# A change to a kernel

A Trainium2 kernel in raw Bass. Each change is traced through the code before it is run; then its result is given, and at the end why.

## The inputs

From the reference program:

~~~python
D_MODEL = 1024
BATCH = 1
SEQ = 256
DEPTH = 2
HEAD_DIM = 64
A_HEADS = D_MODEL // (4 * HEAD_DIM)
B_HEADS = D_MODEL // (2 * HEAD_DIM)
C_HEADS = D_MODEL // HEAD_DIM
A_QK = A_HEADS * 2 * HEAD_DIM
A_VW = A_HEADS * 2 * HEAD_DIM
B_W = B_HEADS * HEAD_DIM
C_W = C_HEADS * HEAD_DIM
EVEN_SPLITS = (A_QK, 2 * A_QK, 2 * A_QK + A_VW, 2 * A_QK + A_VW + B_W,
               2 * A_QK + A_VW + 2 * B_W, 2 * A_QK + A_VW + 3 * B_W)
EVEN_IN = 2 * A_QK + A_VW + 3 * B_W + B_HEADS
EVEN_OUT = A_VW + B_W
N_GROUPS = 4
N_EXPERTS = 8
TOP_K = 2
D_EXPERT = D_MODEL // 2
ROPE_THETA = 10000.0
Q_BLOCK = 128
RMS_EPS = 1e-6
FORGET_BIAS = 3.0
MAX_POS_OFFSET = 1024
kernel_name = 'hybrid_diff_fox_stickbreak_hmoe'
_drawn_inputs = setup_inputs
def setup_inputs(seed: int = 0) -> dict:
    key = jax.random.key(seed)
    ks = jax.random.split(key, 32)
    f32 = jnp.float32
    def nrm(k, shape, s):
        return jax.random.normal(k, shape, f32) * s
    n_even = (DEPTH + 1) // 2
    n_odd = DEPTH // 2
    D = D_MODEL
    positions = (jnp.arange(SEQ, dtype=jnp.int32)[None, :]
                 + jax.random.randint(ks[2], (BATCH, 1), 0, MAX_POS_OFFSET, dtype=jnp.int32))
    return {
        'x': nrm(ks[0], (BATCH, SEQ, D), 1.0),
        'c': nrm(ks[1], (BATCH, D), 1.0),
        'positions': positions,
        'mod_w': nrm(ks[3], (DEPTH, D, 6 * D), 0.5 * D ** -0.5),
        'mod_b': nrm(ks[4], (DEPTH, 6 * D), 0.02),
        'norm1_g': 1.0 + nrm(ks[5], (DEPTH, D), 0.02),
        'norm2_g': 1.0 + nrm(ks[6], (DEPTH, D), 0.02),
        'ev_w_in': nrm(ks[7], (n_even, D, EVEN_IN), D ** -0.5),
        'ev_b_f': FORGET_BIAS + nrm(ks[8], (n_even, B_HEADS), 0.5),
        'ev_qn_a': 1.0 + nrm(ks[9], (n_even, HEAD_DIM), 0.02),
        'ev_kn_a': 1.0 + nrm(ks[10], (n_even, HEAD_DIM), 0.02),
        'ev_lam': nrm(ks[11], (n_even, 4, HEAD_DIM), 0.1),
        'ev_subln_g': 1.0 + nrm(ks[12], (n_even, 2 * HEAD_DIM), 0.02),
        'ev_qn_b': 1.0 + nrm(ks[13], (n_even, HEAD_DIM), 0.02),
        'ev_kn_b': 1.0 + nrm(ks[14], (n_even, HEAD_DIM), 0.02),
        'ev_w_out': nrm(ks[15], (n_even, EVEN_OUT, D), EVEN_OUT ** -0.5),
        'od_w_in': nrm(ks[16], (n_odd, D, 3 * C_W), D ** -0.5),
        'od_w_out': nrm(ks[17], (n_odd, C_W, D), C_W ** -0.5),
        'moe_w_gr': nrm(ks[18], (DEPTH, D, N_GROUPS), D ** -0.5),
        'moe_b_gr': nrm(ks[19], (DEPTH, N_GROUPS), 0.01),
        'moe_w_er': nrm(ks[20], (DEPTH, N_GROUPS, D, N_EXPERTS), D ** -0.5),
        'moe_b_er': nrm(ks[21], (DEPTH, N_GROUPS, N_EXPERTS), 0.01),
        'moe_w1': nrm(ks[22], (DEPTH, N_GROUPS, N_EXPERTS, D, D_EXPERT), D ** -0.5),
        'moe_w3': nrm(ks[23], (DEPTH, N_GROUPS, N_EXPERTS, D, D_EXPERT), D ** -0.5),
        'moe_w2': nrm(ks[24], (DEPTH, N_GROUPS, N_EXPERTS, D_EXPERT, D), D_EXPERT ** -0.5),
    }
def setup_inputs(seed=0):
    import zlib
    import numpy as np
    out = dict(_drawn_inputs(seed))
    spreads = {}
    factors = {'norm1_g': 6.726,
     'norm2_g': 3.399,
     'ev_qn_a': 8.0,
     'ev_kn_a': 8.0,
     'ev_lam': 2.701,
     'ev_subln_g': 8.0,
     'ev_qn_b': 8.0,
     'ev_kn_b': 8.0,
     'moe_b_gr': 8.0,
     'moe_b_er': 6.251}
    for name, (base, spread) in spreads.items():
        noise = np.random.default_rng([zlib.crc32(name.encode()), seed]).standard_normal(out[name].shape)
        drawn = base * np.exp(spread * noise) if base else spread * noise
        out[name] = __import__('jax').numpy.asarray(drawn.astype(out[name].dtype))
    for name, factor in factors.items():
        out[name] = (out[name] * factor).astype(out[name].dtype)
    return out
~~~

## The kernel

This version passes the check below. Parts that the changes do not touch are left out, as marked.

~~~python
import math
from contextlib import ExitStack
import numpy as np
import concourse.bass as bass
from concourse import mybir
ALU = mybir.AluOpType
ACT = mybir.ActivationFunctionType
F32 = mybir.dt.float32
I32 = mybir.dt.int32
AX_X = mybir.AxisListType.X
P = 128
D = 1024
T = 256
TT = T // P
KC = D // P
DEPTH = 2
HD = 64
NHH = 16
# ... lines 19 to 27 left out
COL = 512
RING = 6
IN_UNITS = 6
OUT_UNITS = D // COL
FIRST, GATE1, SECOND, GATE2, NEXT, HIGH = range(6)
# ... lines 33 to 54 left out
LATE_SUMS_BANK = 5
# ... lines 56 to 67 left out
ROUTER_LOADS_AT = 15
ALONE_AT = (3, 1)
APART_AT = (4, 4)
# ... lines 71 to 77 stand in the diff
HT_STEPS = 6
O_SQUARE_AT = 11
COPY_FIRST_FROM = 10
# ... lines 81 to 86 left out
ATT = P + T
SCALE = HD ** -0.5
# ... lines 89 to 141 left out
        self.eng, self.sem, self.n, self.more = eng, sem, 0, 0
    def link(self, ins):
        self.n += 1
        ins.then_inc(self.sem, 1)
        self.eng.wait_ge(self.sem, self.n + self.more)
class Machine:
    pass
def allocate(nc, ctx):
# ... lines 150 to 152 left out
    def sem(name):
        return ctx.enter_context(nc.semaphore(name))
    m.bank = [ctx.enter_context(nc.psum_tensor(f"bank{i}", [P, COL], F32)) for i in range(8)]
# ... lines 156 to 164 left out
    m.hT = m.tokens[:, TT * D:TT * D + KC * T].rearrange("p (k t) -> p k t", k=KC)
# ... lines 166 to 194 left out
    m.raw = [m.work[:, i * COL:(i + 1) * COL] for i in range(2)]
# ... lines 196 to 198 left out
    m.first_b = [m.tmp, m.tmp2]
    m.first_g = m.normed[0][0:KC, 0:P]
    spare = [m.att[:, 2 * D + LOGITS * i:2 * D + LOGITS * (i + 1)] for i in range(2)]
# ... lines 202 to 207 stand in the diff
    m.ident = sb("ident", [P, P])
    m.upper = sb("upper", [P, P])
    m.above = sb("above", [P, P])
    m.ones = sb("ones", [P, T])
# ... lines 212 to 214 left out
    m.causal = sb("causal", [P, ATT])
    m.carry = m.causal
    m.strict = sb("strict", [P, ATT])
    m.iota = sb("iota", [P, T])
    m.iota_i = m.raw[0][:, 0:T].bitcast(I32)
# ... lines 220 to 234 left out
    m.f_part = m.h[:, 1, 2 * T:3 * T]
# ... lines 236 to 238 left out
    m.row_sum = sb("row_sum", [P, NHH, TT])
    m.row_inv = sb("row_inv", [P, NHH, TT])
# ... lines 241 to 254 left out
    m.ring_full = [sem(f"ring_full{i}") for i in range(EXPERT_SLOTS)]
    m.alone_full = sem("alone_full")
    m.low_full = [sem(f"low_full{i}") for i in range(2)]
    m.last_full = sem("last_full")
    m.apart_full = sem("apart_full")
    m.lead_full = sem("lead_full")
    m.ring_used = sem("ring_used")
    m.mod_used = sem("mod_used")
    m.got = {n: sem(f"got_{n}") for n in ("x", "c", "small", "mod_cols", "late_cols", "gate_b", "router")}
    m.stored = sem("stored")
# ... lines 265 to 278 stand in the diff
        for path in ("first", "more"):
            if l and path == "first":
                m.moe[l, path] = m.moe[0, path]
                continue
            m.moe[l, path] = {n: sem(f"{n}_{path}{l}") for n in (
                "sel_made", "gate_made", "gathered", "seated_dve", "seated_act", "silu_done", "hid_ready", "turned", "turned_copied",
                "y_half", "y_copied")}
# ... lines 286 to 292 stand in the diff
    if path == "first":
        eng.wait_ge(m.ring_used, l * (LAYER_UNITS - EXPERT_UNITS) + PE_UNITS[l] + units + QUAD_UNITS * n)
    else:
        eng.wait_ge(m.moe[l, path]["used"], units + QUAD_UNITS * n)
# ... lines 297 to 315 left out
def program_sync(sp, m, a, out):
# ... lines 317 to 354 left out
    for l in range(DEPTH):
# ... lines 356 to 392 left out
        for i in range(PAIR_UNITS):
# ... lines 394 to 405 left out
            if i == ALONE_AT[l]:
                sp.wait_ge(m.s["sums_added"], l + 1)
                sp.wait_ge(m.s["row_made"], 4 * l + 2)
                alone_load(l)
            if i == APART_AT[l]:
                sp.wait_ge(m.s["pv_done"], 12 + 16 * l)
# ... lines 412 to 416 left out
        s = m.moe[l, "more"]
        sp.wait_ge(m.s["over_ready"], l + 1)
        with sp.If(sp.value_load(m.over_i[0:1, 1:2]) > 0):
            sp.wait_ge(m.ring_used, g0 + PAIR_UNITS * LAST_PAIR)
            with sp.Fori(1, ROUNDS) as r:
                with sp.Fori(0, QUADS) as quad:
                    n = (r - 1) * QUADS + quad
                    for u in range(QUAD_UNITS):
                        if u >= RING:
                            sp.wait_ge(s["used"], QUAD_UNITS * n + u - RING + 1)
# ... lines 427 to 433 stand in the diff
    rows = out.rearrange("b (t p) d -> p (b t) d", p=P)
    for i in range(OUT_UNITS * TT):
        half, t = divmod(i, TT)
        cols = slice(half * COL, (half + 1) * COL)
        sp.wait_ge(m.s["y1_ready" if t else "y_ready"], half + 1)
# ... lines 439 to 441 left out
def program_pool(pool, m):
    done, step = m.s["consts"], m.pool_step
    def mask(tile, pattern, mult, op, fill, base=0):
        return pool.affine_select(out=tile, in_=tile, compare_op=op, fill=fill, base=base,
                                  pattern=pattern, channel_multiplier=mult)
    pool.memset(m.eps[:, :], EPS).then_inc(m.s["eps_ready"], 1)
    pool.memset(m.ident[:, :], 0.0).then_inc(step, 1)
    for i in range(2):
        pool.memset(m.first_b[i][:, :], 0.0).then_inc(m.s["first_b_clear"], 1)
    pool.memset(m.ones[:, :], 1.0).then_inc(done, 1)
    pool.wait_ge(step, 1)
    mask(m.ident[:, :], [[-1, P]], 1, ALU.not_equal, 1.0).then_inc(done, 1)
# ... lines 454 to 457 left out
    pool.memset(m.f_wide[:, :, :], 0.0).then_inc(m.s["f_clear"], 1)
    pool.memset(m.gate_b[:, :], 0.0).then_inc(m.s["gate_b_clear"], 1)
# ... lines 460 to 466 left out
    for lo in (0, 2 * P):
# ... lines 468 to 473 left out
    for b in range(4):
        ins = mask(m.pick[:, b % 2, :], [[0, P]], 1, ALU.not_equal, 1.0, base=-32 * b)
# ... lines 476 to 493 left out
    for lo, base in ((0, -1), (P, P - 1), (2 * P, -1)):
# ... lines 495 to 504 left out
    for half in range(2):
# ... lines 506 to 539 left out
    lo, second = MOD_ROWS[group][0], int(group == SECOND)
# ... lines 541 to 549 left out
def program_tensor(pe, m):
    s, bank = m.s, m.bank
# ... lines 552 to 555 left out
    def mod_products(l, group, e):
# ... lines 557 to 559 left out
        if group == GATE2 and e == 0 and l == 0:
            pe.wait_ge(s["cols_ready"], 2)
        elif group == GATE2 and e == 0:
            pe.wait_ge(s["proj_copied"], TT * IN_UNITS * (l + 1))
# ... lines 564 to 572 left out
    def turn_gains():
        pe.wait_ge(m.got["mod_cols"], 16 * FIRST_LOADS)
        pe.transpose(bank[3][:, 2 * KC:3 * KC], m.first_g, m.ident[0:KC, 0:KC]).then_inc(s["low_made"], 1)
    def first_cols(half):
        pe.wait_ge(s["part_ready" if half else "low_part"], 1)
        b = bank[first_bank(half)]
        for k in range(4):
            last = pe.matmul(b[:, 2 * k:2 * k + 2], m.part[:, k * P:(k + 1) * P], m.pick[:, :, 0],
                             start=True, stop=True, skip_group_check=True)
        last.then_inc(s["cols_made" if half else "low_made"], 1)
    def keep_clock(b, n):
        for i in range(n):
            pe.matmul(bank[b][:, 0:T], m.ones[:, 0:P], m.ones[:, :], start=True, stop=True, skip_group_check=True)
# ... lines 586 to 593 stand in the diff
                             start=True, stop=True, skip_group_check=True, tile_position=(0, 32 * j))
        last.then_inc(s["sums_added"], 1)
    def mod_cols(l, group):
        b = bank[cols_bank(l, group)]
        pe.wait_ge(s["part_ready"], PARTS[l][group])
        for k in range(KC):
            for half in range(2):
                last = pe.matmul(b[64 * half:64 * half + 64, 2 * k:2 * k + 2], m.part[:, 64 * k:64 * k + 64],
                                 m.hot[:, half:4:2], start=True, stop=True, skip_group_check=True,
                                 tile_position=(0, 64 * half))
        last.then_inc(s["cols_made"], 1)
    def mod_row(l, group, half):
        by_dve = l == 1 and group == GATE1
        if by_dve:
            pe.wait_ge(s["gates_summed"], 1)
        else:
            pe.wait_ge(s["part_ready"], PARTS[l][group])
        if group == GATE1 and half == 1:
            pe.wait_ge(s["row_ready"], 4 * l + 1)
        picked, rows = (m.ones[:, 0:P], m.gate_sum[:, half * COL:(half + 1) * COL]) if by_dve else (m.pick[:, half, :], m.part[:, :])
        pe.matmul(bank[row_bank(group, half)][:, :], picked, rows, start=True, stop=True).then_inc(s["row_made"], 1)
    def turn_tokens(n):
        for t in range(TT):
            pe.wait_ge(s["h1_ready" if t else "h0_ready"], n // 2 + 1)
            for k in range(KC):
                rows = m.h[:, t, k:D:KC] if n else m.h[:, t, k * P:(k + 1) * P]
                last = pe.transpose(turned_at(bank, n, k, t), rows, m.ident[:, :])
            last.then_inc(s["hT_turned"], 1)
    def products(b, t, w, ks, cols=COL):
        for k in ks:
            last = pe.matmul(bank[b][:, 0:cols], m.hT[:, k, t * P:(t + 1) * P], w[:, k, :],
                             start=(k == 0), stop=(k == KC - 1))
        return last
    def forget_gates():
        pe.wait_ge(m.got["small"], 16 * SMALL_LOADS)
        for k in range(KC):
# ... lines 630 to 642 stand in the diff
        pe.matmul(bank[7][:, 16:24], m.upper[:, :], f0, start=True, stop=True)
        pe.matmul(bank[7][:, 24:32], m.ones[:, 0:P], f0, start=True, stop=False)
        pe.matmul(bank[7][:, 24:32], m.upper[:, :], f1, start=False, stop=True)
# ... lines 646 to 652 stand in the diff
        done = TT * IN_UNITS * l
        if l == 0 and i < LOW_ITEMS and 0 in parts:
            pe.wait_ge(m.low_full[u], 16)
        if parts[-1 if l == 0 and i < LOW_ITEMS else 0] == (l == 0 and i < LOW_ITEMS):
            full(l, IN_AT[l][u])
        if 0 in parts:
            if i >= EARLY_ITEMS + 2:
                pe.wait_ge(s["proj_copied"], done + i - 1)
            elif i >= 4:
                pe.wait_ge(s["proj_copied"], done + i - 3)
# ... lines 663 to 671 left out
        if 1 in parts:
            last.then_inc(s["proj_done"] if half == 0 else m.ring_used, 1)
    def turn_qk(j):
        pe.wait_ge(s["qk_normed"], j + 1)
        if j >= 4:
            pe.wait_ge(s["qk_copied"], j)
# ... lines 678 to 707 left out
    def scores(l, hh):
# ... lines 709 to 714 left out
        if hh == 8:
            pe.wait_ge(s["proj_copied"], TT * IN_UNITS * l + EARLY_ITEMS + 4)
            if l == 0:
                pe.wait_ge(s["qk_copied"], 8)
                pe.wait_ge(s["cum_copied"], 2)
                pe.wait_ge(s["rows_ready"], 2)
        if hh >= 2:
            pe.wait_ge(s["sc_moved"] if l == 0 else s["sb_arg"], hh)
        last = {}
        for t, lo, n in ((0, 0, P), (1, P, T)):
# ... lines 725 to 728 left out
            for half in range(2 if fox else 0):
                rows = slice(64 * half, 64 * half + 64)
                last[half] = pe.matmul(bank[half][:, lo:lo + n], m.head_row[rows, hh - 8 + half, :],
                                       m.cum_k[rows, 0:n], start=False, stop=True, skip_group_check=True)
        for half in range(2):
            last[half].then_inc(s["scored"], 1)
    def turn_weights(l, w, src, n):
        if w >= 1:
            pe.wait_ge(s["pT_copied"], n)
        else:
            pe.wait_ge(s["row_ready"], 4 * l + 2)
        for i in range(3):
            last = pe.transpose(bank[2][:, i * P:(i + 1) * P], src[:, i * P:(i + 1) * P], m.ident[:, :])
        last.then_inc(s["p_turned"], 1)
    def mix_values(l, w, n):
        pe.wait_ge(s["pT_copied"], n + 1)
# ... lines 745 to 751 stand in the diff
        if half == 1 and lo == 0:
            pe.wait_ge(s["proj_copied"], TT * IN_UNITS * (l + 1))
        pT = m.pT[w % 2]
        o0, o1 = (bank[o_bank(half, t)][:, lo:lo + wide] for t in range(TT))
        v0, v1 = (m.v[:, t, out:out + wide] for t in range(TT))
        pe.matmul(o0, pT[:, 0:P], v0, start=True, stop=True, skip_group_check=True)
# ... lines 758 to 766 stand in the diff
                                    m.ident[:, :])
            last.then_inc(s["oT_turned"], 1)
# ... lines 769 to 781 stand in the diff
    def attend(l):
        for step in range(NHH + LAG[l] + 1):
            if step < NHH and step % 2 == 0:
# ... lines 785 to 787 left out
            if w is not None:
                n = 12 * l + w
                if l == 1:
                    pe.wait_ge(s["sb_exp"], w + 1)
                elif w < 4:
                    pe.wait_ge(s["w_ready"], 2 * (w + 1))
# ... lines 794 to 801 stand in the diff
            if step < 2:
                mod_row(l, GATE1, step)
            if l == 0 and SECOND_AT <= step < SECOND_AT + 4:
                mod_products(l, SECOND, step - SECOND_AT)
            if step == ADD_SUMS_AT[l]:
                add_sums(l)
            if step == SECOND_COLS_AT[l]:
                mod_cols(l, SECOND)
            if l == 0 and 2 <= step < 6:
                turn_qk(step + 2)
            if step == GATE2_AT[l][0]:
                mod_products(l, GATE2, 0)
            if step == O_TURN_AT[l]:
                turn_half(l, 0)
            if step == GATE2_AT[l][1]:
# ... lines 817 to 823 stand in the diff
                router_bias(l)
            if l == 0 and i == 0:
                mod_cols(1, FIRST)
    def router_bias(l):
        pe.wait_ge(s["router_scaled"], l + 1)
        b = bank[2][:, COL - LOGITS:COL]
        pe.matmul(b, m.ones[:, 0:P], m.shift_sum, start=True, stop=False, skip_group_check=True)
        pe.matmul(b, m.ones[0:1, 0:P], m.r_b[0:1, l, :], start=False, stop=True, skip_group_check=True).then_inc(
            s["bias_made"], 1)
    def turn_rows(l):
        pe.wait_ge(s["bias_ready"], l + 1)
        pe.wait_ge(s["part_ready"], PARTS[l][GATE2])
# ... lines 836 to 840 left out
    def route(l):
        for t in range(TT):
# ... lines 843 to 845 left out
            for k in range(KC):
                last = pe.matmul(b, m.hT[:, k, t * P:(t + 1) * P], m.r_w[:, l, k, :], start=(k == 0), stop=(k == KC - 1),
                                 skip_group_check=True)
        last.then_inc(s["routed"], 1)
# ... lines 850 to 859 left out
        pe.matmul(bank[1][:, NE:2 * NE], m.ones[:, 0:P], m.sent[:, 0, :], start=False, stop=True,
                  skip_group_check=True).then_inc(s["ranked"], 1)
        pe.matmul(bank[0][:, 3 * P:3 * P + NE], m.ones[:, 0:P], m.sent[:, 0, :], start=True, stop=False,
                  skip_group_check=True)
        pe.matmul(bank[0][:, 3 * P:3 * P + NE], m.ones[:, 0:P], m.sent[:, 1, :], start=False, stop=True,
                  skip_group_check=True).then_inc(s["ranked"], 1)
    def quad_of_experts(e, n, seats_made, weights, landed, used, halves=False, end=None, end_fill=0, lead_fill=0):
# ... lines 867 to 874 left out
        for which in range(2):
            for j in range(4):
                landed(4 * which + j)
            for k in range(KC):
                if which == 0 and k % 4 == 0:
                    pe.wait_ge(e["seated_act" if k else "seated_dve"], 4 * n + 4)
                for j in range(4):
                    last = pe.matmul(bank[which][32 * j:32 * j + 32, :], m.seated[:, k, 32 * j:32 * j + 32],
                                     weights(4 * which + j, k * FE),
                                     start=(k == 0), stop=(k == KC - 1),
                                     skip_group_check=True, tile_position=(0, 32 * j))
# ... lines 886 to 897 left out
        for c in range(FC):
# ... lines 899 to 905 left out
            for half in range(2):
# ... lines 907 to 910 left out
                for j in range(4):
                    w = weights(8 + c, j * D + half * COL) if halves else weights(8 + j, c * D + half * COL)
                    last = pe.matmul(bank[half][32 * j:32 * j + 32, :], m.hidT[:, c, 32 * j:32 * j + 32], w,
                                     start=(c == 0), stop=(c == FC - 1),
                                     skip_group_check=True, tile_position=(0, 32 * j))
# ... lines 916 to 919 left out
        for half in range(2):
# ... lines 921 to 977 left out
    for l in range(DEPTH):
        if l == 0:
# ... lines 980 to 984 left out
            pe.wait_ge(s["consts"], CONSTS)
# ... lines 986 to 1003 left out
    return (0, 1, 3, 4)[i % 4] if i < EARLY_ITEMS else 3 + i % 2
def turn_bank(j):
# ... lines 1006 to 1011 stand in the diff
    return (2, 2, 3, 3, 3, 2)[group]
# ... lines 1013 to 1019 stand in the diff
    return 2
def modulation(m, n):
# ... lines 1022 to 1024 left out
def weights_of(l, hh):
    if not 0 <= hh < NHH:
# ... lines 1027 to 1037 left out
    lo = k % 4 * P
# ... lines 1039 to 1042 left out
    lo = k % 2 * T
# ... lines 1044 to 1049 left out
def program_scalar(act, m, a):
    s, bank = m.s, m.bank
# ... lines 1052 to 1055 left out
        chain.link(fn(out, x, ACT.Ln, scale=1.0 / n, bias=m.eps[:, 0:1]))
# ... lines 1057 to 1098 left out
    def copy_row(l, i):
        act.wait_ge(s["row_made"], 4 * l + i + 1)
        group, half = GATE1 if i < 2 else GATE2, i % 2
        row = m.gate1 if i < 2 else m.gate2
        act.copy(row[:, half * COL:(half + 1) * COL], bank[row_bank(group, half)][:, :]).then_inc(s["row_ready"], 1)
    def copy_item(l, i):
        u, half = divmod(i, 2)
        wait_item(act, m, s["proj_done"], l, u, half)
        b, group = bank[proj_bank(i)], u // 3
        if u % 3 == 2:
            act.copy(m.v[:, half, group * COL:(group + 1) * COL], b[:, :]).then_inc(s["proj_copied"], 1)
        elif l == 0:
            j = 4 * group + i % EARLY_ITEMS
            if j >= 2:
                act.wait_ge(s["qk_normed"], j - 1)
            act.copy(m.raw[j % 2][:, :], b[:, :]).then_inc(s["proj_copied"], 1)
        else:
            out = m.qk[:, 2 * group + u % 3, 2 * half:2 * half + 2, :]
            act.copy(out, b[:, :].rearrange("p (c t) -> p c t", c=2)).then_inc(s["proj_copied"], 1)
    def root8(n):
        act.wait_ge(s["var8_ready"], n + 1)
        inverse_root(m.sq_sum[:, :], m.rstd[:, :], HD if n < 8 else 2 * HD).then_inc(s["rstd8_done"], 1)
    def copy_qk(j):
        act.wait_ge(s["qk_turned"], j + 1)
        t = j % 2
        act.copy(m.qk[:, j // 2, :, t * P:(t + 1) * P],
                 bank[turn_bank(j)][:, :].rearrange("p (c t) -> p c t", c=4)).then_inc(s["qk_copied"], 1)
    def project_early(l):
# ... lines 1127 to 1133 stand in the diff
                copy_qk(i - 3)
            if l == 0 and i < 4:
                root8(i)
        if l == 0:
            copy_qk(3)
    def late_item(l, step):
# ... lines 1140 to 1143 left out
        if l == 0 and 3 <= step <= 6:
            copy_qk(step + 1)
        if l == 0 and 1 <= step <= 4:
# ... lines 1147 to 1153 stand in the diff
    def copy_weights(l, step):
        w = weights_of(l, step - LAG[l])
        if w is None:
# ... lines 1157 to 1165 stand in the diff
            fn(m.normed[t][:, :], bank[o_bank(0, t)][:, :], ACT.Square).then_inc(s["o_squared"], 1)
    def attend_even():
        for step in range(NHH + LAG[0]):
# ... lines 1169 to 1171 left out
            if step < NHH:
                act.wait_ge(s["sc_ready"], step + 1)
                if step >= 2:
                    if step <= 9 and step % 2:
                        act.wait_ge(s["w_ready"], 2 * (step // 2))
                    elif step <= 9:
                        act.wait_ge(s["p_turned"], min(step // 2, 4))
                    else:
                        act.wait_ge(s["p_turned"], step - 5)
                for t, lo, n in ((0, 0, P), (1, P, T)):
                    fn(m.pr[step % 2][:, lo:lo + n], m.sc[step % 2][:, lo:lo + n], ACT.Exp, scale=SCALE,
                       bias=m.low[:, step, t:t + 1], accum_out=m.row_sum[:, step, t:t + 1]).then_inc(
# ... lines 1184 to 1189 stand in the diff
                root8(8)
            if step == O_TURN_AT[0]:
                copy_turned_half(0, 0)
    def attend_odd():
        for step in range(NHH + LAG[1]):
            late_item(1, step)
            if step < NHH:
                b = step % 2
                act.wait_ge(s["scored"], NHH + step + 1)
                if step >= 2:
                    act.wait_ge(s["sb_arg"], step - 1)
                chain.link(fn(m.sc[b][:, :], bank[b][:, 0:ATT], ACT.Abs, scale=SCALE))
# ... lines 1202 to 1204 left out
            if 0 <= hh < NHH:
                act.wait_ge(s["sb_arg"], hh + 1)
                if hh >= 2:
                    act.wait_ge(s["p_turned"], 12 + hh - 1)
                fn(m.pr[hh % 2][:, :], m.normed[hh % 2][:, 0:ATT], ACT.Exp).then_inc(s["sb_exp"], 1)
# ... lines 1210 to 1241 left out
    fn(m.c_act[:, :], m.c_col[:, :], ACT.Silu).then_inc(s["c_act_done"], 1)
    first_biases(act, m, a)
    for l in range(DEPTH):
        act.preload_act_table_set(EXP_AND_LN)
        if l == 0:
            act.wait_ge(s["eps_ready"], 1)
# ... lines 1248 to 1257 left out
            project_early(0)
            attend_even()
        else:
# ... lines 1261 to 1267 stand in the diff
            act.wait_ge(s["part_ready"], PARTS[l][GATE2])
            load_gate_b(act, m, a, l + 1)
        experts(l)
    for half in range(OUT_UNITS):
        act.wait_ge(m.moe[DEPTH - 1, "end"], half + 1)
        act.copy(m.x[:, 1, half * COL:(half + 1) * COL], bank[5 + 2 * half][:, :]).then_inc(s["y1_ready"], 1)
# ... lines 1274 to 1276 left out
def wide(ap, n):
    return ap.unsqueeze(2).to_broadcast([*ap.shape, n])
def each(ap, n):
    return ap.unsqueeze(1).to_broadcast([ap.shape[0], n, ap.shape[1]])
def program_vector(dve, m):
    s, bank = m.s, m.bank
    chain = Chain(dve, m.dve_step)
    link = chain.link
    tt, ts, stt = dve.tensor_tensor, dve.tensor_scalar, dve.scalar_tensor_tensor
# ... lines 1286 to 1303 left out
    def mod_part(l, group):
# ... lines 1305 to 1315 left out
        if group in (FIRST, SECOND):
# ... lines 1317 to 1320 left out
        for lo in (0, 64):
            if (lo == 0) == (group == GATE1):
                ins = tt(out[lo:lo + 64, :], b[lo:lo + 64, :], m.gate_b[lo:lo + 64, :], ALU.add)
            else:
                ins = dve.tensor_copy(out[lo:lo + 64, :], b[lo:lo + 64, :])
            ins.then_inc(s["part_ready"], 1)
    def sum_mods(l, group, e):
# ... lines 1328 to 1330 left out
        for i in range(4):
# ... lines 1332 to 1336 left out
            if k == 0:
                ins = ts(total, w, c, None, ALU.mult)
            else:
                ins = stt(total, w, c, total, ALU.mult, ALU.add)
# ... lines 1341 to 1346 left out
            dve.sem_inc(s["cols_summed"], 1)
    def sum_next(j, n):
        for j in range(j, j + n):
# ... lines 1350 to 1356 left out
            if k == 0:
                ins = ts(total, w, c, None, ALU.mult)
            else:
                ins = stt(total, w, c, total, ALU.mult, ALU.add)
# ... lines 1361 to 1371 left out
        dve.sem_inc(s["gates_summed"], 1)
# ... lines 1373 to 1385 left out
    def first_gains():
        dve.wait_ge(s["low_made"], 1)
        dve.tensor_copy(m.norm_g[:, 0, 0, :], bank[3][:, 2 * KC:3 * KC]).then_inc(chain.sem, 1)
        chain.n += 1
    def first_half(half):
        wait_dense(dve, m, 0, MOD_AT[0][HIGH if half else FIRST][1])
        tt(m.part[:, :], bank[mod_bank(FIRST)][:, :], m.first_b[half][:, :], ALU.add).then_inc(
            s["part_ready" if half else "low_part"], 1)
        if half:
            dve.wait_ge(s["cols_made"], 1)
        else:
            dve.wait_ge(s["low_made"], 2)
            dve.wait_ge(chain.sem, chain.n)
# ... lines 1399 to 1401 left out
        ready = s["cols_ready" if half else "low_ready"]
# ... lines 1403 to 1408 left out
            dve.wait_ge(s["hT_turned"], TT * n + TT)
            ts(out, turned_at(bank, n, k, None), scale[:, k:k + 1], shift[:, k:k + 1],
               ALU.mult, ALU.add).then_inc(s["hT_dve"], 1)
# ... lines 1412 to 1432 stand in the diff
        raw, t, which = m.raw[i % 2], i % TT, i // TT
        tmp, out = m.tmp, m.normed[i % 2]
        dve.wait_ge(s["proj_copied"], (i if i < 4 else i + EARLY_ITEMS - 4) + 1)
        link(tt(tmp[:, :], raw[:, :], raw[:, :], ALU.mult))
        dve.tensor_reduce(m.sq_sum[:, :], heads(tmp[:, :], 8), AX_X, ALU.add).then_inc(s["var8_ready"], 1)
        dve.wait_ge(s["rstd8_done"], i + 1)
        link(tt(heads(tmp[:, :], 8), heads(raw[:, :], 8), wide(m.rstd[:, :], HD), ALU.mult))
        if i >= 2:
            dve.wait_ge(s["qk_turned"], i - 1)
        g = each(m.head_g[:, which, :], 8)
        if which >= 2:
            tt(heads(out[:, :], 8), heads(tmp[:, :], 8), g, ALU.mult).then_inc(s["qk_normed"], 1)
            dve.wait_ge(s["qk_normed"], i + 1)
# ... lines 1446 to 1454 left out
        tt(a, x1, cos, ALU.mult).then_inc(chain.sem, 1)
        tt(b, x2, sin, ALU.mult).then_inc(chain.sem, 1)
        tt(c, x2, cos, ALU.mult).then_inc(chain.sem, 1)
# ... lines 1458 to 1462 left out
    def soften(hh):
# ... lines 1464 to 1469 left out
        else:
# ... lines 1471 to 1473 left out
            stt(sc[:, P:ATT], b[:, P:ATT], m.cum_q[:, 1, hh - 8:hh - 7], m.causal[:, P:ATT], ALU.add,
                ALU.add).then_inc(s["sc_moved"], 1)
            dve.wait_ge(chain.sem, chain.n)
        dve.wait_ge(s["sc_moved"], hh + 1)
        link(dve.tensor_reduce(m.low[:, hh, 0:1], sc[:, 0:P], AX_X, ALU.max))
        link(dve.tensor_reduce(m.low[:, hh, 1:2], sc[:, P:ATT], AX_X, ALU.max))
        ts(m.low[:, hh, :], m.low[:, hh, :], -SCALE, None, ALU.mult).then_inc(s["sc_ready"], 1)
    def subtract_parts(w):
        hh = 2 * w + 1
        dve.wait_ge(s["prob_done"], 2 * (hh + 1))
        link(dve.reciprocal(m.row_inv[:, hh - 1:hh + 1, :], m.row_sum[:, hh - 1:hh + 1, :]))
        link(ts(m.row_inv[:, hh, :], m.row_inv[:, hh, :], m.lam_s[:, 0:1], None, ALU.mult))
        for t, lo, n in ((0, 0, P), (1, P, T)):
            p0, p1 = m.pr[0][:, lo:lo + n], m.pr[1][:, lo:lo + n]
            link(ts(p1, p1, m.row_inv[:, hh, t:t + 1], None, ALU.mult))
            stt(p0, p0, m.row_inv[:, hh - 1, t:t + 1], p1, ALU.mult, ALU.add).then_inc(s["w_ready"], 1)
    def attend_even():
        summed = NEXT_AHEAD
        for step in range(NHH):
            soften(step)
            if step == SECOND_PART_AT[0]:
                mod_part(0, SECOND)
            if step == SECOND_COLS_AT[0]:
                mod_cols(0, SECOND)
            if step >= 2 and step % 2 == 0 and step <= 8:
                subtract_parts(step // 2 - 1)
            if 1 <= step <= 4:
# ... lines 1501 to 1526 stand in the diff
        shifted = m.tmp2[:, 0:KC * LOGITS].rearrange("p (k n) -> p k n", k=KC)
        link(tt(shifted, w, wide(m.shift[:, :], LOGITS), ALU.mult))
        link(dve.tensor_reduce(m.shift_sum, shifted.rearrange("p k n -> p n k"), AX_X, ALU.add))
        tt(w, w, wide(m.scale[:, :], LOGITS), ALU.mult).then_inc(s["router_scaled"], 1)
# ... lines 1531 to 1533 left out
    def sum_squares():
        for t in range(TT):
            dve.wait_ge(s["o_squared"], t + 1)
            ins = dve.tensor_reduce(m.sq_sum[:, 4 * t:4 * t + 4], heads(m.normed[t][:, :], 4), AX_X, ALU.add)
            if t == 0:
                link(ins)
            else:
                ins.then_inc(s["var8_ready"], 1)
    def norm_heads():
        dve.wait_ge(s["rstd8_done"], 9)
        for t in range(TT):
            tt(heads(m.normed[t][:, :], 4), heads(bank[o_bank(0, t)][:, :], 4),
               wide(m.rstd[:, 4 * t:4 * t + 4], 2 * HD), ALU.mult).then_inc(s["o_ready"], 1)
    def break_stick(hh):
        b = hh % 2
        z, sp, arg, keep, kept = bank[b][:, 0:ATT], m.sc[b][:, :], m.normed[b][:, 0:ATT], m.tmp, m.tmp2
# ... lines 1550 to 1561 left out
        for step in range(NHH):
# ... lines 1563 to 1585 left out
    def add_out(l, half, i):
        t, u = divmod(i, OUT_UNITS)
        cols = slice(u * COL, (u + 1) * COL)
        wait_out(l, half, i)
        dve.wait_ge(s["row_ready"], 4 * l + 2)
        tt(m.tmp[:, :], bank[out_bank(half, i)][:, :], m.gate1[:, cols], ALU.mult).then_inc(s["out_moved"], 1)
        dve.wait_ge(s["out_moved"], 8 * l + 4 * half + i + 1)
        ins = tt(m.x[:, t, cols], m.x[:, t, cols], m.tmp[:, :], ALU.add)
        if half == 1 and u == OUT_UNITS - 1:
            ins.then_inc(s["x_added"], 1)
        else:
            link(ins)
# ... lines 1598 to 1660 left out
        dve.tensor_copy(m.over_i[:, :], m.over[:, :]).then_inc(s["over_ready"], 1)
# ... lines 1662 to 1684 left out
        for half in range(OUT_UNITS):
# ... lines 1686 to 1693 left out
    def experts(l):
# ... lines 1695 to 1709 left out
        for half in range(OUT_UNITS):
            dve.wait_ge(m.moe[l, "end"], half + 1)
            for t in range(TT if l + 1 < DEPTH else 1):
                ins = dve.tensor_copy(m.x[:, t, half * COL:(half + 1) * COL], bank[4 + 2 * half + t][:, :])
# ... lines 1714 to 1720 left out
    dve.tensor_copy(m.c_wide[:, :, :], wide(m.c_act[:, :], 32)).then_inc(s["c_ready"], 1)
# ... lines 1722 to 1797 left out
~~~

## The check

Each version is built for the chip and then run in the instruction-level simulator with its race detector on. The run must end, and the outputs must be finite and agree with the reference within bounds. A version can fail by a data race, a semaphore race, a deadlock, NaN or inf, wrong values, a read of memory that it has not written, or a refusal by the build. The simulator fills memory that was never written with NaN and refuses most reads of bytes that still belong to an earlier tile.

## Change 1, to the kernel above

~~~diff
--- before.py
+++ after.py
@@ -71,7 +71,7 @@
 SECOND_PART_AT = (12, 2)
 SECOND_COLS_AT = (13, 4)
 GATE2_AT = ((14, 15), (13, 13))
-ADD_SUMS_AT = (17, 1)
+ADD_SUMS_AT = (18, 1)
 NEXT_AHEAD = 4
 NEXT_SUMS = {0: 5, 1: 1, 2: 1, 3: 1, 4: 1, 5: 1, 6: 1, 7: 1}
 PARTS = ({FIRST: 1, GATE1: 3, SECOND: 4, GATE2: 7}, {FIRST: 5, SECOND: 8, GATE2: 10})
@@ -202,6 +202,9 @@
     m.shift_sum, m.bias = spare
     m.logits = m.att[:, 2 * D + 2 * LOGITS:2 * D + 4 * LOGITS].rearrange("p (t n) -> p t n", t=TT)
     m.sc, m.pr, m.pT = ([m.att[:, i * ATT:(i + 1) * ATT] for i in pair] for pair in ((0, 1), (2, 3), (4, 5)))
+    m.pT4 = m.pT + [m.h[:, 1, T + i * ATT:T + (i + 1) * ATT] for i in range(2)]
+    m.inv_wide = [m.raw[0][:, i * T:(i + 1) * T] for i in range(2)]
+    m.inv_rows = [m.raw[1][:, i * T:(i + 1) * T] for i in range(2)]
     m.c_col = sb("c_col", [P, KC])
     m.c_act = sb("c_act", [P, KC])
     m.c_wide = sb("c_wide", [P, KC, 32])
@@ -265,14 +268,14 @@
     m.dve_step = sem("dve_step")
     m.act_step = sem("act_step")
     m.pool_step = sem("pool_step")
-    names = """low_part low_made low_ready first_b_clear consts eps_ready gate_b_clear f_clear f_pick_ready f_turned f_copied rows_ready c_act_done c_ready part_ready gates_summed cols_summed sums_added cols_made cols_ready row_made row_ready
+    names = """low_part low_made low_ready first_b_clear consts eps_ready gate_b_clear f_clear f_pick_ready forget_pe forget_dve rows_ready c_act_done c_ready part_ready gates_summed cols_summed sums_added cols_made cols_ready row_made row_ready
         rstd_done h0_ready h1_ready hT_turned hT_dve hT_act
-        proj_done proj_copied var8_ready rstd8_done qk_normed qk_turned qk_copied f_out f_abs  f_ln f_ready cum_done cum_copied
+        proj_done proj_copied var8_ready rstd8_done qk_normed qk_turned qk_copied f_ln f_ready cum_copied
         ang_ready trig_done lam_ready lam_exp
-        scored sc_moved sc_ready prob_done w_ready p_turned pT_copied pv_done o_squared o_ready oT_turned oT_copied
+        scored sc_moved sc_ready prob_done w_ready p_turned pT_copied pv_done o_squared o_ready inv_ready inv_turned inv_copied mixed oT_turned oT_copied
         out_done out_moved x_added carry_ready sb_soft sb_arg sb_exp
         router_scaled bias_made bias_ready logits_moved
-        x_placed routed r_arg_ready r_exp h_chunked sent_ready ranked over_ready y_ready y1_ready"""
+        x_placed routed r_arg_ready r_exp h_chunked sent_ready ranked over_ready y_ready y1_ready more_loaded"""
     m.s = {n: sem(n) for n in names.split()}
     m.moe = {}
     for l in range(DEPTH):
@@ -286,7 +289,6 @@
         for i in range(RING):
             m.moe[l, "more"][f"full{i}"] = sem(f"more_full{i}_{l}")
         m.moe[l, "more"]["used"] = sem(f"more_used_{l}")
-        m.moe[l, "more"]["quads"] = sem(f"more_quads_{l}")
         m.moe[l, "end"] = sem(f"moe_end_{l}")
     return m
 def wait_used(eng, m, l, path, n, units):
@@ -427,7 +429,7 @@
                         sp.dma_start(unit_tile(m.slots[u % RING], u), expert_unit(m, a, l, quad, u)).then_inc(
                             s[f"full{u % RING}"], 16)
                     sp.wait_ge(s["used"], QUAD_UNITS * (n + 1))
-                    sp.sem_inc(s["quads"], 1)
+                    sp.sem_inc(m.s["more_loaded"], 1)
         for i in range(PAIR_UNITS * LAST_PAIR, EXPERT_UNITS - len(ALONE)):
             sp.wait_ge(m.ring_used, released(l, i - EXPERT_SLOTS))
             expert_load(i, i // QUAD_UNITS, unit_at(i), i // QUAD_UNITS == QUADS - 1)
@@ -586,8 +588,8 @@
     def add_sums(l):
         pe.wait_ge(s["cols_summed"], l + 1)
         if l == 0:
-            pe.wait_ge(s["sc_moved"], NHH)
-        out = bank[0 if l == 0 else LATE_SUMS_BANK]
+            pe.wait_ge(s["inv_copied"], 4)
+        out = bank[LATE_SUMS_BANK]
         for j in range(4):
             i, half = divmod(j, 2)
             last = pe.matmul(out[32 * j:32 * j + 32, :], m.ones[:, 0:32], m.cols_sum[i][:, half * COL:(half + 1) * COL],
@@ -630,13 +632,13 @@
             j = k % 4
             last = pe.matmul(bank[7][32 * j:32 * j + 32, P:P + T], m.f_wide[:, k, :], m.hT[:, k, :],
                              start=(k < 4), stop=(k >= 4), skip_group_check=True, tile_position=(0, 32 * j))
-        last.then_inc(s["f_turned"], 1)
+        last.then_inc(s["forget_pe"], 1)
     def forget_turns():
-        pe.wait_ge(s["f_copied"], 1)
+        pe.wait_ge(s["forget_dve"], 1)
         pe.wait_ge(s["f_pick_ready"], 1)
         for t in range(TT):
             last = pe.matmul(bank[7][:, 8 * t:8 * t + 8], m.f_part[:, t * P:(t + 1) * P], m.f_pick, start=True, stop=True)
-        last.then_inc(s["f_out"], 1)
+        last.then_inc(s["forget_pe"], 1)
     def forget_sums():
         pe.wait_ge(s["f_ready"], 2)
         f0, f1 = m.log_f[:, 0, :], m.log_f[:, 1, :]
@@ -646,7 +648,7 @@
         f0, f1 = m.log_f2[:, 0, :], m.log_f2[:, 1, :]
         pe.matmul(bank[7][:, 128:256], f0, m.upper[:, :], start=True, stop=True)
         pe.matmul(bank[7][:, 256:384], f0, m.ones[:, 0:P], start=True, stop=False)
-        pe.matmul(bank[7][:, 256:384], f1, m.upper[:, :], start=False, stop=True).then_inc(s["cum_done"], 1)
+        pe.matmul(bank[7][:, 256:384], f1, m.upper[:, :], start=False, stop=True).then_inc(s["forget_pe"], 1)
     def project_item(l, i, parts=(0, 1)):
         u, half = divmod(i, 2)
         slot = DENSE_AT[l][IN_AT[l][u]][0]
@@ -745,7 +747,7 @@
         if l == 0 and w < 4:
             out, wide = w * 2 * HD, 2 * HD
         else:
-            out, wide = ((w - 4) * HD + COL if l == 0 else w * HD), HD
+            out, wide = w * HD, HD
         half, lo = divmod(out, COL)
         if l == 0 and w == 0:
             pe.wait_ge(s["cum_copied"], 2)
@@ -758,9 +760,32 @@
         pe.matmul(o1, pT[:, P:2 * P], v0, start=True, stop=False, skip_group_check=True)
         pe.matmul(o1, pT[:, 2 * P:3 * P], v1, start=False, stop=True, skip_group_check=True).then_inc(
             s["pv_done"], 1)
+    def mix_pair(j):
+        w0 = 4 + 2 * j
+        pe.wait_ge(s["pT_copied"], w0 + 2)
+        if j == 0:
+            pe.wait_ge(s["proj_copied"], TT * IN_UNITS)
+        if j >= 2:
+            pe.wait_ge(s["sc_moved"], NHH)
+        out = bank[fox_bank(j)][:, j % 2 * T:(j % 2 + 1) * T]
+        for t, lo, n in ((0, 0, T), (1, P, P)):
+            for i in range(2):
+                v = m.v[:, t, COL + (2 * j + i) * HD:COL + (2 * j + i + 1) * HD]
+                ins = pe.matmul(out[64 * i:64 * i + 64, lo:lo + n], v, m.pT4[(w0 + i) % 4][:, t * T:t * T + n],
+                                start=(t == 0), stop=(t == 1), skip_group_check=True, tile_position=(0, 64 * i))
+                if t == 1:
+                    ins.then_inc(s["pv_done"], 1)
+    def turn_sums(j):
+        pe.wait_ge(s["inv_ready"], j + 1)
+        if j:
+            pe.wait_ge(s["inv_copied"], j)
+        for t in range(TT):
+            last = pe.transpose(bank[5][:, T + t * P:T + (t + 1) * P], m.inv_wide[j % 2][:, t * P:(t + 1) * P],
+                                m.ident[:, :])
+        last.then_inc(s["inv_turned"], 1)
     def turn_half(l, half):
         for t in range(TT):
-            pe.wait_ge(s["o_ready"], 2 * TT * l + TT * half + t + 1)
+            pe.wait_ge(s["o_ready"], TT * l + TT * half + t + 1)
             o = m.normed[t][:, :] if l == 0 and half == 0 else m.h[:, t, half * COL:(half + 1) * COL]
             for c in range(4):
                 last = pe.transpose(bank[o_bank(half, t)][:, c * P:(c + 1) * P], o[:, c * P:(c + 1) * P],
@@ -769,13 +794,16 @@
     def project_out(l, half, i):
         t, u = divmod(i, OUT_UNITS)
         slot = full(l, OUT_AT[l][half])
-        pe.wait_ge(s["oT_copied"], 2 * TT * l + TT * half + (TT if i else 1))
+        if l == 1 or half == 0:
+            pe.wait_ge(s["oT_copied"], TT * l + TT * half + (TT if i else 1))
         if half == 0 and i >= 2:
             pe.wait_ge(s["out_moved"], 8 * l + i - 1)
         if half == 1 and i < 2:
             pe.wait_ge(s["out_moved"], 8 * l + 3 + i)
         w = slot_tall(m, slot)
         for k in range(4):
+            if l == 0 and half == 1 and i == 0:
+                pe.wait_ge(s["mixed"], k + 1)
             last = pe.matmul(bank[out_bank(half, i)][:, :], m.hT[:, 4 * half + k, t * P:(t + 1) * P],
                              w[:, k, u * COL:(u + 1) * COL], start=(k == 0), stop=(k == 3))
         last.then_inc(s["out_done"] if i < 3 else m.ring_used, 1)
@@ -794,8 +822,13 @@
                 else:
                     pe.wait_ge(s["prob_done"], 2 * (hh + 1))
                 turn_weights(l, w, m.pr[0 if l == 0 and w < 4 else hh % 2], n)
+            if l == 0 and hh in (9, 11, 13, 15):
+                turn_sums((hh - 9) // 2)
             w = weights_of(l, hh - 1)
-            if w is not None:
+            if w is not None and l == 0 and w >= 4:
+                if w % 2:
+                    mix_pair(w // 2 - 2)
+            elif w is not None:
                 mix_values(l, w, 12 * l + w)
             for i, part in LATE_PARTS[l].get(step, []):
                 project_item(l, i, (part,))
@@ -817,7 +850,8 @@
                 mod_products(l, GATE2, 1)
             if O_OUT_AT[l] <= step < O_OUT_AT[l] + 4:
                 project_out(l, 0, step - O_OUT_AT[l])
-        turn_half(l, 1)
+        if l == 1:
+            turn_half(1, 1)
         for i in range(4):
             project_out(l, 1, i)
             if i == 0:
@@ -1006,6 +1040,8 @@
     return 5 + j % 2 if j < 4 else 5
 def o_bank(half, t):
     return 6 + t if half == 0 else 4 + t
+def fox_bank(j):
+    return (4, 4, 0, 1)[j]
 def out_bank(half, i):
     return 6 + i % 2 if half == 0 or i < 2 else i - 2
 def mod_bank(group):
@@ -1013,7 +1049,7 @@
 def first_bank(half):
     return 5 if half else 3
 def late_bank(group):
-    return {FIRST: 0, SECOND: LATE_SUMS_BANK, GATE2: 3}[group]
+    return {FIRST: LATE_SUMS_BANK, SECOND: LATE_SUMS_BANK, GATE2: 3}[group]
 def cols_bank(l, group):
     if group == SECOND:
         return LATE_SUMS_BANK if l else 3
@@ -1127,7 +1163,7 @@
         for i in range(EARLY_ITEMS):
             copy_item(l, i)
             if l == 0 and i == 1:
-                act.wait_ge(s["f_abs"], 1)
+                act.wait_ge(s["forget_dve"], 2)
                 chain.link(fn(m.f_t[:, 1], m.f_t[:, 1], ACT.Exp, scale=-1.0))
                 fn(m.f_t[:, 1], m.f_t[:, 1], ACT.Ln, bias=1.0).then_inc(s["f_ln"], 1)
             if i >= 3 and l == 0:
@@ -1147,7 +1183,7 @@
             root8(step + 3)
     def copy_turned_half(l, half):
         for t in range(TT):
-            act.wait_ge(s["oT_turned"], 2 * TT * l + TT * half + t + 1)
+            act.wait_ge(s["oT_turned"], TT * l + TT * half + t + 1)
             fn(m.hT[:, 4 * half:4 * half + 4, t * P:(t + 1) * P],
                bank[o_bank(half, t)][:, :].rearrange("p (k t) -> p k t", k=4), ACT.Copy,
                scale=m.sub_g[:, 0:1] if l == 0 and half == 0 else 1.0).then_inc(s["oT_copied"], 1)
@@ -1157,9 +1193,17 @@
             return
         n = 12 * l + w
         act.wait_ge(s["p_turned"], n + 1)
-        if w >= 2:
+        if l == 0 and w >= 8:
+            act.wait_ge(s["pv_done"], w // 2 * 2 - 2)
+        elif w >= 2 and not (l == 0 and w >= 6):
             act.wait_ge(s["pv_done"], n - 1)
-        act.copy(m.pT[w % 2][:, :], bank[2][:, 0:ATT]).then_inc(s["pT_copied"], 1)
+        pT = m.pT4[w % 4] if l == 0 and w >= 4 else m.pT[w % 2]
+        act.copy(pT[:, :], bank[2][:, 0:ATT]).then_inc(s["pT_copied"], 1)
+    def copy_sums(j):
+        act.wait_ge(s["inv_turned"], j + 1)
+        if j >= 2:
+            act.wait_ge(s["mixed"], j - 1)
+        act.copy(m.inv_rows[j % 2][:, :], bank[5][:, T:2 * T]).then_inc(s["inv_copied"], 1)
     def square_heads():
         act.wait_ge(s["pv_done"], 4)
         for t in range(TT):
@@ -1184,6 +1228,8 @@
                         s["prob_done"], 1)
             if step < COPY_FIRST_FROM:
                 copy_weights(0, step)
+            if step in (11, 13, 15, 17):
+                copy_sums((step - 11) // 2)
             if step == O_SQUARE_AT:
                 square_heads()
             if step == O_SQUARE_AT + 1:
@@ -1261,7 +1307,7 @@
             modulate(2)
             project_early(1)
             attend_odd()
-        copy_turned_half(l, 1)
+            copy_turned_half(1, 1)
         norm_rows(l)
         route(l)
         if l + 1 < DEPTH:
@@ -1412,21 +1458,21 @@
     def heads(ap, n):
         return ap.rearrange("p (h e) -> p h e", h=n)
     def copy_forget():
-        dve.wait_ge(s["f_turned"], 1)
-        dve.tensor_copy(m.f_part, bank[7][:, P:P + T]).then_inc(s["f_copied"], 1)
+        dve.wait_ge(s["forget_pe"], 1)
+        dve.tensor_copy(m.f_part, bank[7][:, P:P + T]).then_inc(s["forget_dve"], 1)
     def forget():
-        dve.wait_ge(s["f_out"], 1)
+        dve.wait_ge(s["forget_pe"], 2)
         z, e, neg = m.f_t[:, 0], m.f_t[:, 1], m.f_t[:, 2]
         link(tt(z, heads(bank[7][:, 0:16], 2), each(m.f_b[:, :], TT), ALU.add))
         link(ts(neg, z, -1.0, None, ALU.mult))
-        tt(e, z, neg, ALU.max).then_inc(s["f_abs"], 1)
+        tt(e, z, neg, ALU.max).then_inc(s["forget_dve"], 1)
         dve.wait_ge(s["f_ln"], 1)
         link(stt(m.log_f[:, :, :], z, 0.0, e, ALU.min, ALU.subtract))
         dve.wait_ge(s["rows_ready"], 1)
         for lo in (0, 64):
             dve.tensor_copy(m.log_f2[:, :, lo:lo + 8], m.log_f[:, :, :]).then_inc(s["f_ready"], 1)
     def forget_sums():
-        dve.wait_ge(s["cum_done"], 1)
+        dve.wait_ge(s["forget_pe"], 3)
         ts(m.cum_q[:, :, :], heads(bank[7][:, 16:32], 2), 1.0 / SCALE, None, ALU.mult).then_inc(s["cum_copied"], 1)
         ts(m.cum_k, bank[7][:, P:P + T], -1.0 / SCALE, None, ALU.mult).then_inc(s["cum_copied"], 1)
     def norm_qk(i):
@@ -1501,26 +1547,40 @@
                 norm_qk(step + 3)
             if step == O_SQUARE_AT + 1:
                 sum_squares()
+            if step in (10, 12, 14):
+                invert_sums((step - 10) // 2)
             if step == O_READY_AT[0]:
                 norm_heads()
+            if step == 15:
+                scale_pair(0)
             sum_next(summed, NEXT_SUMS.get(step, 0))
             summed += NEXT_SUMS.get(step, 0)
         dve.sem_inc(s["cols_summed"], 1)
-        for i in range(2):
-            add_out(0, 0, i)
+        invert_sums(3)
+        add_out(0, 0, 0)
+        scale_pair(1)
+        add_out(0, 0, 1)
+        scale_pair(2)
+        add_out(0, 0, 2)
+        scale_pair(3)
         mod_part(1, FIRST)
-        add_out(0, 0, 2)
-        dve.wait_ge(s["prob_done"], 2 * NHH)
-        link(dve.reciprocal(m.row_inv[:, 8:16, :], m.row_sum[:, 8:16, :]))
-        dve.wait_ge(s["pv_done"], 12)
-        for t in range(TT):
-            tt(heads(m.h[:, t, COL:D], 8), heads(bank[o_bank(1, t)][:, :], 8), wide(m.row_inv[:, 8:16, t], HD),
-               ALU.mult).then_inc(s["o_ready"], 1)
         add_out(0, 0, 3)
         scale_router(0)
         mod_cols(1, FIRST)
         copy_bias(0)
         mod_part(0, GATE2)
+    def invert_sums(j):
+        dve.wait_ge(s["prob_done"], 2 * (10 + 2 * j))
+        if j >= 2:
+            dve.wait_ge(s["inv_turned"], j - 1)
+        sums = m.row_sum[:, 8 + 2 * j:10 + 2 * j, :].rearrange("p h t -> p t h")
+        dve.reciprocal(m.inv_wide[j % 2].rearrange("p (t h e) -> p t h e", t=TT, h=2),
+                       sums.unsqueeze(3).to_broadcast([P, TT, 2, HD])).then_inc(s["inv_ready"], 1)
+    def scale_pair(j):
+        dve.wait_ge(s["pv_done"], 4 + 2 * max(j, 1) + 2)
+        dve.wait_ge(s["inv_copied"], j + 1)
+        tt(m.hT[:, 4 + j, :], bank[fox_bank(j)][:, j % 2 * T:(j % 2 + 1) * T], m.inv_rows[j % 2][:, :],
+           ALU.mult).then_inc(s["mixed"], 1)
     def scale_router(l):
         dve.wait_ge(m.got["router"], 16 * ROUTER_LOADS)
         w = m.r_w[:, l, :, :]
~~~

### Trace

1. Hunks in order.
 - ADD_SUMS_AT[0] goes 17 to 18.
 - New views: pT4 (pT plus h[:,1,256:640] and h[:,1,640:1024]), inv_wide in raw[0], inv_rows in raw[1].
 - Semaphores: forget_pe, forget_dve, inv_ready, inv_turned, inv_copied, mixed and more_loaded replace five forget names and two `quads`.
 - add_sums(0) and late_bank(FIRST) move from bank 0 to bank 5.
 - mix_pair writes banks 4, 4, 0, 1; turn_sums writes bank 5, columns 256:512.
 - turn_half, project_out and copy_turned_half count anew; layer 0 loses its second turned half.
 - copy_weights gets new waits; copy_sums is added.
 - DVE: invert_sums and scale_pair replace the old normalisation.

2. Semaphore merge. forget_pe is raised only by PE, in the order forget_gates, forget_turns, forget_sums; the DVE waits are 1, 2, 3. forget_dve is raised by DVE: copy (1), absolute value (2); PE waits 1, ACT waits 2. Each has a single raiser in program order, so no wait can be met by the wrong increment. The names lose 5 and gain 7, and two `quads` go, so the total is unchanged. No printed line waits on more_loaded.

3. Step numbers. copy_sums at ACT steps 11, 13, 15, 17 pairs with turn_sums at hh 9, 11, 13, 15, consistent with LAG[0] = 2. ACT then runs steps 0..17 and PE 0..18, so copy_sums(3) and add_sums at 18 both occur. mix_pair runs when hh-1 is 9, 11, 13, 15: w = 5, 7, 9, 11, j = 0..3, PE steps 12, 14, 16, 18.

4. Arithmetic of mix_pair. pT holds (t0,s0), (t1,s0), (t1,s1). The t=0 product uses pT[:,0:256] into columns 0:256 with start; t=1 uses pT[:,256:384] into 128:256 without start. Head 2j+i lands on partitions 64i..64i+63. The target hT[:,4+j,:] needs feature 512+(2j+i)*64+e, which is that row. Does the start for i=1 clear bits of i=0? The Trainium skill's PSUM page gives the zero region as bank × written quadrants; quadrants 2,3 differ from 0,1. For j=1 in bank 4 the start clears bits of j=0, whose group has ended; its data stays.

5. Normaliser. inv_wide is (t,h,e) = 2*2*64 = 256 wide. Each transpose of 128 columns gives rows h*64+e and token columns, written at 256+t*128, copied to inv_rows, multiplied elementwise. This matches the layout of step 4. The reciprocal has three free dimensions with one step of 0, SBUF to SBUF. scale_pair takes one PSUM tensor and one SBUF tensor, which DVE allows.

6. pT slots. w=4 waits pv_done 3 and w=5 waits 4, the users w=2, 3. w=6, 7 have no wait and take the new h areas. w=8, 9 wait 6 (pair 0 done); w=10, 11 wait 8 (pair 1 done). Could w=6, 7 overwrite something live in h[:,1]? f_part is columns 512:768, read by forget_turns long before. Where cum_k and head_row live is left out; columns 0:256 of that row are avoided.

7. Bank 4, 0, 1 reuse. mix_pair(0) waits proj_copied 12, so late projections in bank 4 are copied. mix_pair(2) waits sc_moved 16, after both score banks are read. scale_pair(0) waits pv_done 4+2+2 = 8, so it does not read bank 4 while pair 1 writes. scale_pair(2) waits 10 and reads bank 0 while pair 3 writes bank 1: different banks. project_out(0,1,2) and (0,1,3) write banks 0, 1; i=0 has already waited mixed 4 at k=3.

8. Bank 5. turn_qk last used it; scores(8) waits qk_copied 8. turn_sums(j) waits inv_copied j; add_sums waits inv_copied 4. mod_part(1, FIRST) reads it before part_ready 5. No overlap remains.

9. raw reuse. norm_qk(7) runs at DVE step 4 and its reads are linked; invert_sums(0) is at step 10. inv_wide[0] is rewritten by j=2 after inv_turned 1, inv_wide[1] by j=3 after 2. inv_rows[0] is rewritten after mixed 1, inv_rows[1] after mixed 2. Whether apart_load covers raw is left out; it starts at pv_done 12, and scale_pair(3) may still read inv_rows[1].

10. Cycles. invert_sums(0) waits prob_done 20, ACT step 9, needing w_ready 8 from DVE step 8. copy_sums(0) needs PE step 11, needing inv_ready 1 only. copy_sums(2) at ACT step 15 needs mixed 1 from DVE step 15, which needs pv_done 8 from PE step 14 and inv_copied 1. Then invert_sums(3) needs prob_done 32, issued before copy_sums(2). PE step 17 needs inv_ready 4 and inv_copied 3. copy_sums(3) needs mixed 2, behind add_out(0,0,0), hence project_out(0,0,0). Four such calls fit in steps up to 18, so the first is at 15 or earlier. add_sums at 18 is therefore reachable, and project_out(0,0,3) needs only out_moved 2. scale_pair(3) needs pv_done 12, which is issued before add_sums; mod_part(1, FIRST) follows. No cycle.

11. Removed waits. The tail's pv_done 12 wait protected pT[1], which overlaps shift_sum at att column 2048; scale_pair(3) keeps pv_done 12 before scale_router. prob_done 32 is in invert_sums(3). hT chunks 4..7 are written after projections ended (pv_done 8 follows proj_copied 12 on PE).

12. Counts for layer 1. Layer 0 now gives 2 each of o_ready, oT_turned and oT_copied; layer 1 waits begin at TT*1+1 = 3. DVE raises for layer 1 stand in left-out lines and are relative to nothing here.

13. Weighing. No printed line shows a fault. The riskiest new access is mix_pair(2) and mix_pair(3) into score banks 0 and 1, closed by `pe.wait_ge(s["sc_moved"], NHH)`; the remaining doubt is the unseen aliases of h and raw. The forecast is a pass.

Verdict before the run: it passes the check (chance of passing: 80 in 100).

### Result

The version passed the check. It also gave the right result on a Trainium2 chip.

## Why change 1 passed

A near version failed with a data race:

~~~text
PsumBankConflict: PSUM bank conflict (core 0): DVE READ(bank4) and the earlier PE WRITE(bank4) both use PSUM bank 4, partitions 0-31, and nothing orders them: the earlier instruction is PE instruction #372 and engine DVE is only synchronized with PE instructions through #366.
Prior Instruction I-1453 :  PE Matmult out=[dt.float32@bank4_set+384:[[512, 64], [1, 128]]] in=[dt.float32@h_set+1536:[[2048, 128], [1, 128]], dt.float32@region_set+5760:[[7424, 128], [1, 64]]] start_tensor_calc=False stop_tensor_calc=True tile_size=(128, 64) tile_position=(0, 0)  update:S[pv_done]++1
[cut]
~~~

From that version to this one:

~~~diff
--- before.py
+++ after.py
@@ -1578,5 +1578,5 @@
                        sums.unsqueeze(3).to_broadcast([P, TT, 2, HD])).then_inc(s["inv_ready"], 1)
     def scale_pair(j):
-        dve.wait_ge(s["pv_done"], 4 + 2 * j + 2)
+        dve.wait_ge(s["pv_done"], 4 + 2 * max(j, 1) + 2)
         dve.wait_ge(s["inv_copied"], j + 1)
         tt(m.hT[:, 4 + j, :], bank[fox_bank(j)][:, j % 2 * T:(j % 2 + 1) * T], m.inv_rows[j % 2][:, :],
~~~

The place most easily broken is PSUM bank 4. `fox_bank` returns `(4, 4, 0, 1)[j]`, so pairs 0 and 1 share it: pair 0 in columns 0:256, pair 1 in 256:512. Disjoint columns do not help. The Trainium skill's PSUM page forbids a TensorE write beside a VectorE read in one bank × quadrant, and the message applies the same rule.

`pv_done` is 4 after the first four weights, 6 after pair 0 and 8 after pair 1. `scale_pair(0)` now waits for `4 + 2 * max(j, 1) + 2` = 8, so pair 1 has finished writing before VectorE reads pair 0's half. Pair 1 also waits for 8. Pair 2 waits for 10 and reads bank 0 while pair 3 writes bank 1; pair 3 waits for 12.

The near version waited for `4 + 2 * j + 2` = 6 at j = 0, which pair 0 alone meets. Its message names a PE write at `bank4_set+384` with 64 partitions and 128 columns. That is pair 1, i = 0, t = 1: 256 + 128 = 384, updating `pv_done` to 7. The DVE read of bank 4 was synchronized only through #366, the write is #372. The DVE instruction is cut from the message, but it is `scale_pair(0)`: `scale_pair(1)` waits for 8 in both versions, the differing line changes only the wait at j = 0, and with that change the version passed.

The trace in hindsight. The forecast was right. Step 7 decided it: `scale_pair(0)` waits for 8, "so it does not read bank 4 while pair 1 writes". One false claim, in step 10: "needing inv_ready 1 only". At PE step 11 `turn_weights` comes first with `pe.wait_ge(s["pT_copied"], n)`, n = 5, and the `prob_done` wait for 20 stands before it; neither closes a cycle. Step 13 ranks banks 0 and 1 as riskiest, while the near run shows bank 4. Steps 3 and 10 inferred `LAG` and `O_OUT_AT`, whose definitions are left out, from printed lines; steps 6, 9 and 12 leave aliases of `h`, `apart_load` and layer 1's increments unseen. The simulator pass settles those doubts for the checked run; the chip's right result shows no harm there.

To carry over. When two accumulation groups are packed into one PSUM bank and another engine reads the first, and the second group's writes do not wait for that read, check that its wait counts the last write to that bank and quadrant, not only the writes to the columns it reads.
